# A change to a kernel

A Trainium2 kernel in raw Bass. Each change is traced through the code before it is run; then its result is given, and at the end why.

## The inputs

From the reference program:

~~~python
D_MODEL = 1024
BATCH = 1
SEQ = 256
DEPTH = 2
LRU_WIDTH = D_MODEL // 2
LRU_BLOCKS = 8
LRU_BLOCK = LRU_WIDTH // LRU_BLOCKS
CONV_WIDTH = 4
LRU_C = 8.0
RET_HEADS = 8
RET_DIM = 64
RET_WIDTH = RET_HEADS * RET_DIM
RET_CHUNK = 128
RET_THETA = 10000.0
AB_IN = 2 * LRU_WIDTH + 4 * RET_WIDTH
AB_OUT = LRU_WIDTH + RET_WIDTH
NSA_HEADS = 16
NSA_KV_GROUPS = 4
NSA_HEAD_DIM = 64
NSA_REP = NSA_HEADS // NSA_KV_GROUPS
KV_WIDTH = NSA_KV_GROUPS * NSA_HEAD_DIM
CMP_LEN = 32
CMP_STRIDE = 16
SLC_LEN = 64
SLC_TOPK = 16
WINDOW = 512
NSA_QBLOCK = 32
ROPE_THETA = 500000.0
ROT_DIM = NSA_HEAD_DIM // 4
NSA_IN = NSA_HEADS * NSA_HEAD_DIM + 6 * KV_WIDTH + 3 * NSA_HEADS
FFN_HIDDEN = ((8 * D_MODEL // 3 + 255) // 256) * 256
EPS = 1e-6
NEG = -1e30
BIG = 1e30
N_EVEN = (DEPTH + 1) // 2
N_ODD = DEPTH // 2
GRID_W = 64
CTX_LEN = 256
HEAD_DIM = 64
BRANCH_W = 256
N_BRANCH = 4
A_Q_HEADS = 4
A_KV_HEADS = 2
D_Q_HEADS = 4
D_KV_HEADS = 2
FNET_GROUPS = 4
SGU_GROUPS = 4
GROUP_W = 64
def setup_inputs(seed=0):
    out = dict(first_inputs(seed))
    for name, value in second_inputs(seed + 1).items():
        if name != "x":
            out[name + "_2"] = value
    return out
def setup_inputs(seed=0):
    import zlib
    import numpy as np
    out = dict(_drawn_inputs(seed))
    spreads = {}
    factors = {'attn_norm': 4.966,
     'conv_b': 2.922,
     'gate_a_b': 8.0,
     'gate_x_b': 8.0,
     'cmp_pe_k': 8.0,
     'cmp_pe_v': 32.118,
     'ffn_norm': 5.9,
     'final_norm': 5.69,
     'ctx_2': 4.615,
     'norm_w_2': 8.0,
     'b_ada_2': 3.622,
     'qn_a_2': 8.0,
     'kn_a_2': 8.0,
     'qn_d_2': 8.0,
     'kn_d_2': 8.0,
     'sink_d_2': 8.0,
     'b_sp_2': 8.0,
     'b_merge_2': 8.0}
    for name, (base, spread) in spreads.items():
        noise = np.random.default_rng([zlib.crc32(name.encode()), seed]).standard_normal(out[name].shape)
        drawn = base * np.exp(spread * noise) if base else spread * noise
        out[name] = jnp.asarray(drawn.astype(out[name].dtype))
    for name, factor in factors.items():
        out[name] = (out[name] * factor).astype(out[name].dtype)
    return out
~~~

## The kernel

This version passes the check below. Parts that the changes do not touch are left out, as marked.

~~~python
import numpy as np
import concourse.bass as bass
from concourse import mybir
from contextlib import ExitStack
F32 = mybir.dt.float32
F32R = mybir.dt.float32r
BF16 = mybir.dt.bfloat16
ALU = mybir.AluOpType
ACT = mybir.ActivationFunctionType
AX = mybir.AxisListType
EPS = 1e-6
NSLOT = 3
# ... lines 13 to 18 left out
    def __getattr__(self, name):
        return lambda *a, **k: self
class Signal:
    def __init__(self, sem):
        self.sem, self.n, self.value = sem, 0, {}
    def tick(self, name=None):
        self.n += 1
        if name is not None:
            self.value[name] = self.n
        return self.sem, 1
    def mark(self, name):
        self.value[name] = self.n
    def now(self):
        return self.sem, self.n
    def of(self, name):
        return self.sem, self.value[name]
class Counting(Signal):
    def of(self, name):
        return self.sem, self.value.get(name, 1)
class Banks:
    def __init__(self, psum):
        self.psum, self.place, self.empty = psum, {}, {}
        self.restart()
    def restart(self):
        self.next, self.holds, self.turns = 0, [None] * 8, {}
    def take(self, name, n=1, among=None):
        if among is None:
            at = (self.next + (n == 2 and self.next % 2)) % 8
            self.next = (at + n) % 8
        else:
            turn = self.turns.get(among, 0)
            at, self.turns[among] = among[turn % len(among)], turn + 1
        gone = {}
        for b in range(at, at + n):
            for sem, value in self.empty.get(self.holds[b], {}).items():
                gone[sem] = max(gone.get(sem, 0), value)
            self.holds[b] = name
        self.place[name] = (at, n)
        return self[name], list(gone.items())
    def __getitem__(self, name):
        at, n = self.place.get(name, (0, 2))
        return self.psum[:, at * 512:(at + n) * 512]
    def emptied(self, name, signal):
        self.empty.setdefault(name, {})[signal.sem] = signal.n
class Box:
    pass
def _params_layout():
    cols, at = {}, 0
    for name, n in [("attn_norm", 16), ("ffn_norm", 16), ("final_norm", 8), ("conv_w", 16), ("conv_b", 4),
                    ("ga_b", 4), ("gx_b", 4), ("lam", 4), ("b_ada", 48), ("norm_w2", 16), ("b_merge", 64),
                    ("qkn", 8), ("cvec", 16), ("sink", 8)]:
        cols[name] = (at, n)
        at += n
    return cols, at
def _consts_layout():
    cols, at = {}, 0
    for name, n in [("ident", 128), ("onerow", 64), ("psum1", 1), ("mhalf", 24), ("bones2", 32), ("bones", 128), ("p8", 128),
                    ("rcos", 256), ("rsin", 256), ("ncos", 256), ("nsin", 256), ("ecos", 15),
                    ("esin", 15), ("acos", 256), ("asin", 256), ("masks", 288), ("evis", 2),
                    ("cs", 128), ("ccos", 1), ("csin", 1), ("cneg", 1), ("csign", 1), ("cn", 512), ("sn", 512),
                    ("decay", 2048)]:
        cols[name] = (at, n)
        at += n
    return cols, at
def build(nc, A, out):
    ctx = ExitStack()
    with ctx:
        def sb(name, cols, dt=F32):
            return ctx.enter_context(nc.sbuf_tensor(name, [128, cols], dt))
        def sem(name):
            return ctx.enter_context(nc.semaphore(name))
        PL, PN = _params_layout()
        CL, CN = _consts_layout()
        with nc.sbuf_tensor("branches", [128, 4096], F32R) as zh, nc.sbuf_tensor("branches_low0", [128, 2048], F32R) as zl0:
            zh, zl0 = zh[:, :], zl0[:, :]
        with nc.sbuf_tensor("early", [128, 4128], F32R) as early:
            EX = early[:, :].rearrange("p (s k n) -> p s k n", s=2, k=8)
        ring = sb("ring", NSLOT * SLOT)
        par = sb("par", PN)
        con = sb("con", CN)
# ... lines 99 to 106 stand in the diff
        identM, causalM, beforeM, endM = MK[:, 0:128], MK[:, 128:256], MK[:, 256:384], MK[:, 384:416]
        SM = sb("SM", 640)
        with nc.sbuf_tensor("arena_below", [128, 5632], F32), nc.sbuf_tensor("hidden", [128, 7168], F32R) as hid:
            HH = hid[:, :].rearrange("p (s a n) -> p s a n", s=2, a=14)
        with nc.sbuf_tensor("merged_low", [128, 4096], F32R) as ml, nc.sbuf_tensor("arena_between", [128, 4096], F32):
            with nc.sbuf_tensor("merged", [128, 4096], F32R) as mh, nc.sbuf_tensor("branches_low1", [128, 2048], F32R) as zl1:
                ml, mh, zl1 = ml[:, :], mh[:, :], zl1[:, :]
        arena = sb("arena", ARENA)
        psum = ctx.enter_context(nc.psum_tensor("psum", [128, 4096], F32))
        s_pe, s_ve, s_ac, s_gp = sem("tensor_did"), sem("vector_did"), sem("scalar_did"), sem("gpsimd_did")
        s_stage = [sem(f"stage_landed{j}") for j in range(NSTAGE)]
        s_hi, s_lo = sem("weight_high"), sem("weight_low")
        s_slot = [sem(f"ring_landed{i}") for i in range(NSLOT)]
        s_const = [sem(f"const_landed{i}") for i in range(6)]
        s_x = [sem(f"x_landed{i}") for i in range(4)]
        s_quarter = [sem(f"quarter_landed{i}") for i in range(4)]
        s_pe2 = sem("pe_landed")
        s_out = sem("out_landed")
        s_swap = {name: sem(f"swapped_{name}") for name in SWAPPED}
        def P(name, i=0, n=1):
            a = PL[name][0] + i
            return par[:, a:a + n]
        def C(name, i=0, n=None):
            a, m = CL[name]
            return con[:, a + i:a + (m if n is None else i + n)]
        def view(at, cols, shape=None, **dims):
            v = arena[:, at:at + cols]
            return v.rearrange(shape, **dims) if shape else v
        four, two = dict(shape="p (a n) -> p a n", a=4), dict(shape="p (a n) -> p a n", a=2)
        eight = dict(shape="p (a n) -> p a n", a=8)
        ident = C("ident")
        SQ0, SQ1 = view(0, 2048, **eight), view(2048, 2048, **eight)
        SQC = C("decay").rearrange("p (k n) -> p k n", k=8)
        RT = SM[:, 256:512]
        MODS = [MOD[:, 48 * l:48 * l + 48].rearrange("p (m v) -> p m v", v=2) for l in range(2)]
        first, cut = CL["bones2"][0] + 2, CL["decay"][0]
        NOW, CTX = slice(0, 256), slice(256, 512)
        FLOW = [("ab_in", c) for c in (2, 3, 4, 5, 6, 7, 8, 9, 0, 1, 10, 11)] + [("ab_out", c) for c in range(4)]
        for l in range(2):
            FLOW += [(f"{n}_{l}", c) for c in range(11) for n in ("w1", "w3")] + [(f"w2_{l}", c) for c in range(11)]
            if l == 0:
                FLOW += [("nsa_in", 4), ("nsa_in", 5), ("nsa_gates", 0)] + [("nsa_in", c) for c in (6, 8, 7, 9, 0, 1, 2, 3)]
                FLOW += [("nsa_out", c) for c in range(4)]
        for l in range(2):
            FLOW += [(f"in_{l}", c) for c in ((1, 4, 0, 3, 2, 5), (0, 3, 2, 5, 1, 4))[l] + (8, 9, 10, 6, 7)]
            FLOW += [(f"merge_{l}", c) for c in range(20)]
            FLOW += [(f"out_{l}", c) for c in range(4)]
        def half(m):
            (name, c), lo = FLOW[m // 2], m % 2 * 1024
            j, i = m % NSTAGE, m // 2 % 2
            return (A[name][c][:, lo:lo + 1024], stage[:, j * 1024:j * 1024 + 1024], WH[i][:, lo:lo + 1024],
                    WL[i][:, lo:lo + 1024], j)
        class Stream:
            def __init__(self):
                self.n = 0
            def ahead(self):
                ms = range(2 * self.n + 2 * (self.n > 0), min(2 * self.n + 4, 2 * len(FLOW)))
                self.n += 1
                return ms
        def quarter(j):
            src, raw, hi, lo, _ = half(j // 2)
            return [v[:, j % 2 * 512:j % 2 * 512 + 512] for v in (src, raw, hi, lo)]
        def load(e, m):
            src, raw, _, _, j = half(m)
            if m >= NSTAGE:
                if m < NSTAGE + 2:
                    e.wait_ge(*ve.of(f"hn.low{2 * m - 2 * NSTAGE + 1}"))
                else:
                    e.wait_ge(s_lo, m - NSTAGE - 1)
            e.dma_start(raw, src).then_inc(s_stage[j], 16)
        def high(e, m):
            _, raw, hi, _, j = half(m)
            e.wait_ge(s_stage[j], 16 * (m // NSTAGE + (j >= 2)))
            if m >= 4 and m % 2 == 0:
                e.wait_ge(*pe.of(f"chunk{m // 2 - 2}"))
            e.activation(hi, raw, ACT.Copy).then_inc(s_hi, 1)
        def low(e, m):
            _, raw, hi, lo, _ = half(m)
            e.wait_ge(s_hi, m - 1)
            e.tensor_tensor(lo, raw, hi.bitcast(F32), ALU.subtract).then_inc(s_lo, 1)
# ... lines 187 to 195 left out
        class Chunk:
            def __init__(self, flow, name, c, blocks=8):
# ... lines 198 to 200 left out
                self.hi, self.lo = [v[self.n % 2].rearrange("p (k c) -> p k c", k=blocks) for v in (WH, WL)]
# ... lines 202 to 1071 left out
        def attend_tensor(e, p, units, S, T, scores, values, beside, steps, last=None, behind=iter(())):
# ... lines 1073 to 1161 left out
        def attend_scalar(e, p, units, S, T, beside, steps, share, done=lambda n: None):
# ... lines 1163 to 1259 left out
        N.S = [view(11250 + 1024 * n, 1024) for n in range(3)]
        N.w2 = view(14340, 128, "p (a c) -> p a c", a=2)
        N.T = [N.Tc] + [view(4096 + 1024 * n, 1024) for n in range(2)]
        N.units, N.at = [], []
# ... lines 1264 to 1271 left out
        for it in range(2):
            for t2 in range(2):
                for f in range(2):
                    for br in range(3):
                        gt = N.gt[:, it, :].rearrange("p (g h b) -> p g h b", g=4, h=4)[:, 2 * t2:2 * t2 + 2,
                                                                                      2 * f:2 * f + 2, br]
                        if br == 0:
                            N.units.append(Unit(2, 16, 128, mask=endM[:, it * 16:it * 16 + 16], gate=gt,
                                                seen=C("evis", it, 1)))
                        else:
                            N.units.append(Unit(2, 128 * (it + 1), 256, mask=causalM, at=128 * it, gate=gt))
                        N.at.append((it, t2, f, br))
# ... lines 1284 to 1741 left out
        class Layer:
            def __init__(self, l):
# ... lines 1744 to 1772 left out
                for br in range(2):
                    for it in range(self.nt):
                        for h in range(2):
                            k0 = 0 if it < 2 else 256
                            rate = self.rs[br][:, 8 + 4 * it + 2 * h:10 + 4 * it + 2 * h].rearrange("p (q h) -> p q h", q=2)
                            self.units.append(Unit(1, 512 - k0, 512, rate,
                                                   (causalM, beforeM)[it] if br == 1 and it < 2 else None, 128 * (1 - it),
                                                   (sink[:, :, h:h + 1], nsink[:, :, h:h + 1]) if br else None))
                            self.at.append((br, it, h, k0))
# ... lines 1782 to 2573 left out
        for signal, before in zip((pe, ve, ac, gp), counted):
# ... lines 2575 to 2646 left out
    before = np.where(i[None, :] >= i[:, None], 0.0, NEG)
# ... lines 2648 to 2670 left out
    I = {k: np.asarray(v) for k, v in inputs.items()}
# ... lines 2672 to 2776 left out
~~~

## The check

Each version is built for the chip and then run in the instruction-level simulator with its race detector on. The run must end, and the outputs must be finite and agree with the reference within bounds. A version can fail by a data race, a semaphore race, a deadlock, NaN or inf, wrong values, a read of memory that it has not written, or a refusal by the build. The simulator fills memory that was never written with NaN and refuses most reads of bytes that still belong to an earlier tile.

## Change 1, to the kernel above

~~~diff
--- before.py
+++ after.py
@@ -99,8 +99,14 @@
         X = sb("X", 4096)[:, :].rearrange("p (k n) -> p k n", k=8)
         XX = sb("XX", 8192, F32R)[:, :].rearrange("p (s k n) -> p s k n", s=2, k=8)
         XH, XL = XX[:, 0], XX[:, 1]
-        WH = [sb(f"WH{i}", 2048, F32R)[:, :] for i in range(2)]
-        WL = [sb(f"WL{i}", 2048, F32R)[:, :] for i in range(2)]
+        sb("apart0", 16)
+        WH = [sb("WH0", 2048, F32R)[:, :]]
+        sb("apart1", 48)
+        WH.append(sb("WH1", 2048, F32R)[:, :])
+        sb("apart2", 96)
+        WL = [sb("WL0", 2048, F32R)[:, :]]
+        sb("apart3", 64)
+        WL.append(sb("WL1", 2048, F32R)[:, :])
         stage = sb("stage", NSTAGE * 1024)
         MOD = sb("MOD", 100)
         MK = sb("masks", 416, BF16)
~~~

### Trace

1. The diff has one hunk.
 - It inserts four unused fp32 tensors: `apart0` (16 columns), `apart1` (48), `apart2` (96), `apart3` (64), in front of `WH0`, `WH1`, `WL0` and `WL1`.
 - The two list comprehensions become a one-element list plus `append`. Shapes, names and F32R dtype of the four weight tensors stay.
 - No PSUM bank, semaphore, wait, instruction or loop is touched. Addresses of everything from `WH0` on move.

2. Shifts: `WH0` moves by 16 * 4 = 64 B, `WH1` by 64 * 4 = 256 B, `WL0` by 160 * 4 = 640 B, `WL1` and all later tensors by 224 * 4 = 896 B. All are multiples of 64 B, so every operand keeps its element alignment. The Trainium skill's SBUF page asks for a start at a multiple of the element size: 4 B for fp32 and 2 B for the bf16 `masks`. Word parity for perf modes is also unchanged.

3. Do the lists hold the same objects? `WH = [sb("WH0", 2048, F32R)[:, :]]` followed by `WH.append(sb("WH1", ...)[:, :])` gives two APs; `WL` likewise. `half(m)` indexes `i = m // 2 % 2`: m=0 gives i=0, lo=0; m=1 gives i=0, lo=1024; m=2 gives i=1, lo=0; m=7 gives i=1, lo=1024. Each slice ends at 2048 at most, inside its own tensor. `Chunk` uses `v[self.n % 2]` for v in `(WH, WL)`, the same pair. Both lists are complete before any instruction is emitted.

4. Could a pad be freed and overlaid? `sb` enters the tensor into `ctx`, which stays open through `build`. The returned handle is dropped, but the context holds the allocation. The pads are never read, so their unwritten bytes cannot produce NaN unless an access leaves its tensor; the printed slices do not.

5. Do the deliberate overlays still line up? `branches` (4096) with `branches_low0` (2048), and `early` (4128), are opened and closed before `ring`, so they share addresses starting at the ring's base. They cover at most 6144 words. After the base come `NSLOT * SLOT`, `par`, `con`, `X` and `XX`, none moved. Even without counting the ring, 232 + 5565 + 4096 + 8192 words lie ahead of the first pad, so these overlays never reach it.

6. Second overlay group: `arena_below` 5632 + `hidden` 7168 = 12800 words, and 4096 + 4096 + 4096 + 2048 = 14336 words, are opened after `SM` and closed before `arena`. All start at the same stack position as `arena`, so all move by 896 B together. For instance `hidden` still begins at arena column 5632, and `merged` at 8192. `N.w2` at 14340 to 14468 puts `arena` at 14468 columns or more, beyond both groups. Relative aliasing is thus identical, and so is the ordering that protects it.

7. Does it fit? Known words: `par` 232, `con` 5565, `X` 4096, `XX` 8192, weights 8192, `MOD` 100, `masks` 208, `SM` 640, `arena` at least 14468: 41693 words, 166772 B. `SLOT`, `NSTAGE` and `ARENA` are defined in left-out lines, so the total cannot be formed. The Trainium skill's SBUF page gives about 208 KiB usable, 212992 B, leaving 46220 B for ring, stages and any further arena. As an illustration only, a 6144-word ring and four stages take 40960 B, leaving 5260 B against 896 B of growth. The printed lines show no overflow.

8. Could timing or synchronisation differ? `load` waits on `s_lo` or `hn.low`, `high` on `s_stage[j]` and `chunk`, `low` on `s_hi`; none reads an address. The ring of two weight buffers still alternates per chunk. The SBUF tensors all start at partition 0 and the change touches no partition slice, so the Vector engine's start quadrants do not change. PSUM placement comes from `Banks`, whose tensor is separate from SBUF.

9. Is any hand-built range spanning `WH` and `WL` as one block possible? Printed uses always take a list element. Left-out lines are not guessed at.

10. Weighing: no fault was found. The riskiest effect is the 896 B move of the arena with its aliases, closed by `arena = sb("arena", ARENA)` being allocated at the same stack position as `arena_below` and `merged_low`. The remaining doubt is the unformed space total. The forecast is that the version builds and gives the same values.

Verdict before the run: it passes the check (chance of passing: 91 in 100).

### Result

The version passed the check. It also gave the right result on a Trainium2 chip.

## Why change 1 passed

A near version failed with a data race:

~~~text
RaceCondition: Single-core race (core 0)
WRITE(split) without proper synchronization with prior op READ(split) which is PE instruction #10, but this WRITE is only synchronized with PE instructions through #0.
Prior Instruction I-64 :  PE Matmult out=[dt.float32@psum_set:[[4096, 128], [1, 256]]] in=[dt.float32r@XX_set+256:[[8192, 128], [1, 256]], dt.float32r@split_set+4128:[[8320, 128], [1, 128]]] start_tensor_calc=False stop_tensor_calc=False tile_size=(128, 128) tile_position=(0, 0) 
[cut]
~~~

From that version to this one:

~~~diff
--- before.py
+++ after.py
@@ -100,6 +100,12 @@
         XX = sb("XX", 8192, F32R)[:, :].rearrange("p (s k n) -> p s k n", s=2, k=8)
         XH, XL = XX[:, 0], XX[:, 1]
-        split = sb("split", 4 * 2048 + 128, F32R)
-        WH, WL = [[split[:, at:at + 2048] for at in ats] for ats in ((16, 2048 + 64), (2 * 2048 + 32, 3 * 2048 + 96))]
+        sb("apart0", 16)
+        WH = [sb("WH0", 2048, F32R)[:, :]]
+        sb("apart1", 48)
+        WH.append(sb("WH1", 2048, F32R)[:, :])
+        sb("apart2", 96)
+        WL = [sb("WL0", 2048, F32R)[:, :]]
+        sb("apart3", 64)
+        WL.append(sb("WL1", 2048, F32R)[:, :])
         stage = sb("stage", NSTAGE * 1024)
         MOD = sb("MOD", 100)
~~~

The real risk is whether the four weight buffers stay disjoint. `high` waits for the tensor engine only under `if m >= 4 and m % 2 == 0`, so the write for m=3 into the upper half of `WH[1]` has no PE wait of its own. It relies on nobody reading those bytes as chunk 0's weights.

The change keeps that true: `WH.append(sb("WH1", 2048, F32R)[:, :])` and `WL = [sb("WL0", 2048, F32R)[:, :]]` are separate live allocations held by `ctx`, and the pads only move them.

The near version cut all four from `split`. `WH[1]` began at 2048 + 64 = 2112 and ended at 4160, while `WL[0]` began at 2 * 2048 + 32 = 4128. They shared 32 columns, 4128 to 4159. The message's PE read is `split_set+4128` with 128 columns, the start of `WL[0]`. The write is not named; it is likely `high` for m=3, covering 3136 to 4159. It fits a write synchronised with PE only through #0.

The deciding rule comes from the message: a write must be ordered after an earlier read of the same bytes. The overlap follows from the printed offsets.

The trace in hindsight. The forecast was right. Step 3 decided it: each half slice ends at 2048 at most, inside its own tensor; step 8 adds that the waits are unchanged. The trace named the arena shift as riskiest and never asked which write into `WH[1]` would be unordered if it touched `WL[0]`. The sums recount: 232, 5565, 41693 words, 166772 B and 46220 B all hold. Step 7's ring and stage sizes were illustrative guesses, steps 5 and 6 assumed stack-like placement, and step 9 left hand-built ranges in left-out lines open. The result settles that the kernel fits and that no moved address spoils this run, in the simulator and on the chip.

To carry over. When buffers that alternate under few waits are moved or carved from one tensor, compute each start and end and check that they are disjoint, because a guard such as `m >= 4` leaves the writes before it with no wait for the tensor engine.
